# Sixteen-tile row groups, one semaphore per transfer and unrolled movers in the scaled matmul-add kernel

A Trainium2 kernel in Tile, reviewed for correctness before it was run.

## The reference

~~~python
import numpy as np
def setup_inputs():
    batch, m, k, n = 16, 512, 1024, 768
    return {
        "x": np.random.randn(batch, m, k).astype(np.float32),
        "weight": np.random.randn(k, n).astype(np.float32),
        "scale": np.float32(0.1),
        "add_value": np.random.randn(batch, m, n).astype(np.float32),
    }
def reference(x: np.ndarray, weight: np.ndarray, scale: float,
              add_value: np.ndarray) -> np.ndarray:
    return (scale * np.matmul(x, weight) + add_value).astype(np.float32)
import numpy as _np_drawn
_drawn = setup_inputs
def setup_inputs():
    _np_drawn.random.seed(67363958)
    return _drawn()
~~~

## The kernel before

This version passed the check below.

~~~python
from contextlib import ExitStack
import concourse.bass as bass
import concourse.tile as tile
from concourse import mybir
from concourse._compat import with_exitstack
P = 128
G = 8
X_SLOTS = 16
A_SLOTS = 32
CUT = 512
MM_BUFS = 4
XT_TILES = 4
VA_BUFS = 2
MOVE = 4
AHEAD = 4
STREAM = [
    ("x", 0, 4), ("w", 0, 4), ("w", 4, 4), ("x", 4, 4), ("a", 0, 8),
    ("x", 8, 4), ("x", 12, 4), ("a", 8, 8), ("x", 16, 8), ("a", 16, 8), ("x", 24, 8),
    ("a", 24, 8), ("x", 32, 8), ("m", 0, 4), ("o", 0, 8), ("o", 8, 8), ("a", 32, 8), ("x", 40, 4),
    ("x", 44, 4), ("a", 40, 8), ("x", 48, 8), ("o", 16, 8), ("o", 24, 8), ("a", 48, 4), ("a", 52, 4),
    ("x", 56, 4), ("x", 60, 4), ("a", 56, 8), ("o", 32, 8), ("o", 40, 8), ("o", 48, 8),
]
LAST = (56, 8)
MARKS = [15, 8, 7, 1]
@with_exitstack
def tile_matmul_scale_add_kernel(
    ctx: ExitStack,
    tc: tile.TileContext,
    x: bass.AP,
    weight: bass.AP,
    scale: float,
    add_value: bass.AP,
    out: bass.AP,
):
    nc = tc.nc
    bf16 = mybir.dt.bfloat16
    fp32 = mybir.dt.float32
    x_f = x.flatten_outer_dims()
    add_f = add_value.flatten_outer_dims()
    out_f = out.flatten_outer_dims()
    M, K = x_f.shape
    _, N = weight.shape
    T = M // P
    KC = K // (2 * P)
    KJ = 2 * KC
    x_v = x_f.rearrange("(g p t) k -> p g t k", p=P, t=G)
    add_v = add_f.rearrange("(g p t) n -> p g t n", p=P, t=G)
    out_v = out_f.rearrange("(g p t) n -> p g t n", p=P, t=G)
    w_v = weight.rearrange("(c p r) n -> p c (r n)", p=P, r=2)
    def rows(view, s, n):
        assert s // G == (s + n - 1) // G
        return view[:, s // G, s % G:s % G + n, :]
    const = ctx.enter_context(tc.tile_pool(name="const", bufs=1))
    psum = ctx.enter_context(
        tc.tile_pool(name="psum", bufs=1, space=bass.MemoryType.PSUM))
    xs = const.tile([P, X_SLOTS, K], fp32, name="xs")
    ao = const.tile([P, A_SLOTS, N], fp32, name="ao")
    w_bf = const.tile([P, KJ, N], bf16, name="w_bf")
    va = [const.tile([P, MOVE * KC, 4, 64], bf16, name=f"va{i}") for i in range(VA_BUFS)]
    xt = const.tile([P, XT_TILES, KC, P], fp32, name="xt")
    mm = psum.tile([P, MM_BUFS, 1024], fp32, name="mm")
    marks = const.tile([P, len(MARKS), 16 * len(MARKS)], fp32, name="marks")
    mark = tc.alloc_semaphore("mark")
    w_sem = [tc.alloc_semaphore(f"w{i}") for i in range(2)]
    x_sem = [tc.alloc_semaphore(f"x{i}") for i in range(X_SLOTS // MOVE)]
    a_sem, a_late = (tc.alloc_semaphore(n) for n in ("a", "a_late"))
    o_sem = [tc.alloc_semaphore(f"o{i}") for i in range(2)]
    by_act, by_pool, pool_go, turned, casts, done, made = (
        tc.alloc_semaphore(name)
        for name in ("by_act", "by_pool", "pool_go", "turned", "casts", "done", "made"))
    TURNED = MOVE * VA_BUFS
    MADE = TURNED + 2 + MM_BUFS - 2
    def slot(t):
        return (t + G) % A_SLOTS
    def sync_engine(eng):
        loads, stores, known = [], [], {}
        def need(sem, value):
            if known.get(sem, 0) < value:
                eng.wait_ge(sem, value)
                known[sem] = value
        for op, s, n in STREAM:
            last = s + n - 1
            if op == "m":
                for i, k in enumerate(MARKS):
                    eng.dma_start(marks[0:k, i, 0:16 * (i + 1)],
                                  w_v[0:k, 0, 0:16 * (i + 1)]).then_inc(mark, 16)
                continue
            if op == "w":
                dst = ao[:, s:s + n, :].rearrange("p (c r) n -> p c (r n)", r=2)
                move, sem = eng.dma_start(dst, w_v[:, s // 2:(s + n) // 2, :]), w_sem[s // 4]
            elif op == "x":
                k = s % X_SLOTS
                if last >= X_SLOTS:
                    moved = 8 * (last + 1 - X_SLOTS) // MOVE
                    need(by_act, moved)
                    need(by_pool, moved)
                    if n == 2 * MOVE:
                        eng.sem_inc(x_sem[k // MOVE + 1], 16)
                move = eng.dma_start(xs[:, k:k + n, :], rows(x_v, s, n))
                sem = x_sem[k // MOVE]
            elif op == "a":
                if loads:
                    need(a_sem, 16 * len(loads))
                if slot(s) == 0:
                    need(casts, KJ)
                if s >= A_SLOTS:
                    i = next(j for j, (a, b) in enumerate(stores) if a <= s - A_SLOTS < a + b)
                    need(o_sem[i % 2], 16 * (i // 2 + 1))
                move = eng.dma_start(ao[:, slot(s):slot(s) + n, :], rows(add_v, s, n))
                if s % G:
                    sem = a_late
                else:
                    sem = a_sem
                    loads.append((s, n))
            else:
                i = len(stores)
                if i > 1:
                    need(o_sem[i % 2], 16 * (i // 2))
                need(made, MADE + last + 1)
                move = eng.dma_start(rows(out_v, s, n), ao[:, slot(s):slot(s) + n, :])
                sem = o_sem[i % 2]
                stores.append((s, n))
            move.then_inc(sem, 16)
    def mover(eng, copy, parity, count, go=None):
        if go is None:
            eng.preload_act_table(mybir.ActivationFunctionType.Copy)
        with eng.Fori(16, 16 * (T // X_SLOTS) + 1, 16) as i:
            for q in range(X_SLOTS // MOVE):
                eng.wait_ge(x_sem[q], i)
                eng.wait_ge(turned, i + (4 * q - 12) if q < 3 else i)
                if go is not None:
                    eng.sem_inc(go, 1)
                k = MOVE * q
                src = xs[:, k:k + MOVE, :].rearrange("p i (c b k) -> p (i c) b k", b=4, k=64)
                for a in (parity, parity + 2):
                    for b in range(4):
                        copy(va[q % VA_BUFS][32 * b:32 * b + 32, :, a, :],
                             src[32 * a:32 * a + 32, :, b, :]).then_inc(count, 1)
    def vector_engine(eng):
        ao_g = ao.rearrange("p (g t) n -> p g t n", t=G)
        def cast_w(s, n):
            eng.wait_ge(w_sem[s // 4], 16)
            eng.tensor_copy(w_bf[:, s:s + n, :], ao[:, s:s + n, :]).then_inc(casts, n)
        def turn(move, half, moves=None):
            if half == 0:
                eng.wait_ge(by_act, moves)
                eng.wait_ge(by_pool, moves)
            q = 2 * half * KC
            eng.transpose(
                xt[:, 2 * half:2 * half + 2, :, :].rearrange("p i c m -> p (i c m)"),
                va[move % VA_BUFS][:, q:q + 2 * KC, :, :].bitcast(fp32).rearrange("p c a k -> p (c a k)"),
            ).then_inc(turned, 2)
        def finish(pair, at, products):
            eng.wait_ge(done, products)
            a = ao_g[:, at, 2 * pair:2 * pair + 2, :]
            q = 2 * (pair % 2)
            eng.scalar_tensor_tensor(
                a, mm[:, q:q + 2, 0:N], float(scale), a,
                op0=mybir.AluOpType.mult, op1=mybir.AluOpType.add).then_inc(made, 2)
        def group(i, at, last):
            eng.wait_ge(a_sem, i)
            for p in range(4):
                if p == 2 and not last:
                    eng.wait_ge(a_late, i)
                finish(p, at, i + (4 * p - 12) if p < 3 else i)
                if p < 2 or not last:
                    turn(1 if p < 2 else 0, p % 2, i + 8 if p == 2 else i)
        cast_w(0, 4)
        cast_w(4, 4)
        turn(0, 0, 8)
        turn(0, 1)
        with eng.Fori(16, 2 * T, 16) as i:
            group(i, bass.ds((i // 16) % (A_SLOTS // G), 1), False)
        s = slot(T - G) // G
        group(2 * T, slice(s, s + 1), True)
    def tensor_engine(eng):
        eng.sem_inc(turned, TURNED)
        eng.sem_inc(made, MADE)
        eng.sem_inc(a_late, 16 * (T // G - 2))
        eng.wait_ge(casts, KJ)
        with eng.Fori(TURNED + 2, TURNED + 2 + T, XT_TILES) as i:
            for q in range(XT_TILES):
                if q % 2 == 0:
                    eng.wait_ge(turned, i + q if q else i)
                    eng.wait_ge(made, i + q if q else i)
                for j in range(KJ):
                    x2 = xt[:, q, j // 2, :].bitcast(bf16).rearrange("p (m r) -> p r m", r=2)
                    for n0, n1 in ((0, CUT), (CUT, N)):
                        m = eng.matmul(
                            mm[:, q, n0:n1], x2[:, j % 2, :], w_bf[:, j, n0:n1],
                            start=(j == 0), stop=(j == KJ - 1))
                if q % 2:
                    m.then_inc(done, 4)
        eng.wait_ge(mark, 16 * len(MARKS))
    with tc.tile_critical(no_gpsimd_drain=True):
        sync_engine(nc.sync)
        mover(nc.scalar, nc.scalar.copy, 0, by_act)
        mover(nc.gpsimd, nc.gpsimd.tensor_copy, 1, by_pool, pool_go)
        vector_engine(nc.vector)
        tensor_engine(nc.tensor)
    s, n = LAST
    nc.sync.dma_start(rows(out_v, s, n), ao[:, slot(s):slot(s) + n, :])
_INS = ['x', 'weight', 'scale', 'add_value']
_OUTS = [((16, 512, 768), 'float32')]
_NUMBERS = {'scale': 0.10000000149011612}
def kernel(**inputs):
    import numpy as _np
    import concourse.bacc as _bacc
    import concourse.tile as _tile
    from concourse import mybir as _mybir
    from concourse.bass_utils import run_bass_kernel_spmd as _run
    nc = _bacc.Bacc("TRN2", target_bir_lowering=False, num_devices=1)
    arrays, args = {}, []
    for name in _INS:
        if name in _NUMBERS:
            args.append(_NUMBERS[name])
            continue
        a = _np.ascontiguousarray(inputs[name])
        if a.dtype.kind in "iu":
            a = a.astype(_np.int64)
        arrays[f"in_{name}_dram"] = a
        args.append(nc.dram_tensor(f"in_{name}_dram", a.shape, _mybir.dt.from_np(a.dtype), kind="ExternalInput").ap())
    for i, (shape, dtype) in enumerate(_OUTS):
        dt = _mybir.dt.from_np(_np.dtype(dtype))
        args.append(nc.dram_tensor(f"out_{i}_dram", shape, dt, kind="ExternalOutput").ap())
    with _tile.TileContext(nc) as tc:
        tile_matmul_scale_add_kernel(tc, *args)
    r = _run(nc, [arrays], core_ids=[0])
    got = tuple(r.results[0][f"out_{i}_dram"] for i in range(len(_OUTS)))
    return got[0]
~~~

## The change

The kernel computes `scale * x @ weight + add_value` on 64 row tiles, with hand-written semaphores inside one critical section. This version interleaves rows in groups of 16 so that transfers can span up to 16 tiles, and rewrites the transfer order as a compact string. Every transfer except the last gets its own semaphore, and `carriers` finds which transfers a consumer must await. The ScalarE, GpSimd and VectorE loops become straight-line code with computed waits, while the weights are staged in `ao` slots 16 to 23 so that the first two add loads need not wait for the casts.

~~~diff
--- before.py
+++ after.py
@@ -3,26 +3,25 @@
 import concourse.tile as tile
 from concourse import mybir
 from concourse._compat import with_exitstack
 P = 128
-G = 8
+G = 16
 X_SLOTS = 16
 A_SLOTS = 32
+W_SLOT = 16
 CUT = 512
 MM_BUFS = 4
 XT_TILES = 4
 VA_BUFS = 2
 MOVE = 4
-AHEAD = 4
-STREAM = [
-    ("x", 0, 4), ("w", 0, 4), ("w", 4, 4), ("x", 4, 4), ("a", 0, 8),
-    ("x", 8, 4), ("x", 12, 4), ("a", 8, 8), ("x", 16, 8), ("a", 16, 8), ("x", 24, 8),
-    ("a", 24, 8), ("x", 32, 8), ("m", 0, 4), ("o", 0, 8), ("o", 8, 8), ("a", 32, 8), ("x", 40, 4),
-    ("x", 44, 4), ("a", 40, 8), ("x", 48, 8), ("o", 16, 8), ("o", 24, 8), ("a", 48, 4), ("a", 52, 4),
-    ("x", 56, 4), ("x", 60, 4), ("a", 56, 8), ("o", 32, 8), ("o", 40, 8), ("o", 48, 8),
-]
-LAST = (56, 8)
-MARKS = [15, 8, 7, 1]
+STREAM = """
+    x0+4 w0+4 w4+4 x4+8 a0+8 a8+8 x12+4 x16+8 a16+16 x24+8 o0+8 x32+8 o8+8 a32+8 x40+8
+    a40+8 x48+8 o16+8 o24+8 a48+4 x56+8 a52+4 a56+8 o32+16 o48+4 o52+8 o60+4
+"""
+def transfers():
+    for word in STREAM.split():
+        s, n = word[1:].split("+")
+        yield word[0], int(s), int(n)
 @with_exitstack
 def tile_matmul_scale_add_kernel(
     ctx: ExitStack,
     tc: tile.TileContext,
@@ -40,8 +39,9 @@
     out_f = out.flatten_outer_dims()
     M, K = x_f.shape
     _, N = weight.shape
     T = M // P
+    MOVES = T // MOVE
     KC = K // (2 * P)
     KJ = 2 * KC
     x_v = x_f.rearrange("(g p t) k -> p g t k", p=P, t=G)
     add_v = add_f.rearrange("(g p t) n -> p g t n", p=P, t=G)
@@ -58,126 +58,111 @@
     w_bf = const.tile([P, KJ, N], bf16, name="w_bf")
     va = [const.tile([P, MOVE * KC, 4, 64], bf16, name=f"va{i}") for i in range(VA_BUFS)]
     xt = const.tile([P, XT_TILES, KC, P], fp32, name="xt")
     mm = psum.tile([P, MM_BUFS, 1024], fp32, name="mm")
-    marks = const.tile([P, len(MARKS), 16 * len(MARKS)], fp32, name="marks")
-    mark = tc.alloc_semaphore("mark")
-    w_sem = [tc.alloc_semaphore(f"w{i}") for i in range(2)]
-    x_sem = [tc.alloc_semaphore(f"x{i}") for i in range(X_SLOTS // MOVE)]
-    a_sem, a_late = (tc.alloc_semaphore(n) for n in ("a", "a_late"))
-    o_sem = [tc.alloc_semaphore(f"o{i}") for i in range(2)]
+    stream = list(transfers())
+    landed = [tc.alloc_semaphore(f"{op}{s}") for op, s, n in stream[:-1]]
     by_act, by_pool, pool_go, turned, casts, done, made = (
         tc.alloc_semaphore(name)
         for name in ("by_act", "by_pool", "pool_go", "turned", "casts", "done", "made"))
     TURNED = MOVE * VA_BUFS
-    MADE = TURNED + 2 + MM_BUFS - 2
-    def slot(t):
-        return (t + G) % A_SLOTS
+    MADE = TURNED + MM_BUFS
+    def carriers(op, s, n):
+        return [sem for (o, a, k), sem in zip(stream, landed)
+                if o == op and a < s + n and s < a + k]
+    def slots(op, s, n):
+        ring = X_SLOTS if op == "x" else A_SLOTS
+        k = s % ring
+        assert k + n <= ring
+        return slice(k, k + n)
+    def engine(eng):
+        known = {}
+        def need(sem, value):
+            if known.get(sem.num if hasattr(sem, "num") else id(sem), 0) < value:
+                eng.wait_ge(sem, value)
+                known[sem.num if hasattr(sem, "num") else id(sem)] = value
+        return need
+    def transfer(eng, op, s, n):
+        if op == "w":
+            dst = ao[:, W_SLOT + s:W_SLOT + s + n, :].rearrange("p (c r) n -> p c (r n)", r=2)
+            return eng.dma_start(dst, w_v[:, s // 2:(s + n) // 2, :])
+        if op == "x":
+            return eng.dma_start(xs[:, slots(op, s, n), :], rows(x_v, s, n))
+        if op == "a":
+            return eng.dma_start(ao[:, slots(op, s, n), :], rows(add_v, s, n))
+        return eng.dma_start(rows(out_v, s, n), ao[:, slots(op, s, n), :])
     def sync_engine(eng):
-        loads, stores, known = [], [], {}
-        def need(sem, value):
-            if known.get(sem, 0) < value:
-                eng.wait_ge(sem, value)
-                known[sem] = value
-        for op, s, n in STREAM:
-            last = s + n - 1
-            if op == "m":
-                for i, k in enumerate(MARKS):
-                    eng.dma_start(marks[0:k, i, 0:16 * (i + 1)],
-                                  w_v[0:k, 0, 0:16 * (i + 1)]).then_inc(mark, 16)
-                continue
-            if op == "w":
-                dst = ao[:, s:s + n, :].rearrange("p (c r) n -> p c (r n)", r=2)
-                move, sem = eng.dma_start(dst, w_v[:, s // 2:(s + n) // 2, :]), w_sem[s // 4]
-            elif op == "x":
-                k = s % X_SLOTS
-                if last >= X_SLOTS:
-                    moved = 8 * (last + 1 - X_SLOTS) // MOVE
-                    need(by_act, moved)
-                    need(by_pool, moved)
-                    if n == 2 * MOVE:
-                        eng.sem_inc(x_sem[k // MOVE + 1], 16)
-                move = eng.dma_start(xs[:, k:k + n, :], rows(x_v, s, n))
-                sem = x_sem[k // MOVE]
-            elif op == "a":
-                if loads:
-                    need(a_sem, 16 * len(loads))
-                if slot(s) == 0:
+        need = engine(eng)
+        for (op, s, n), sem in zip(stream, landed):
+            last = s + n
+            if op == "x" and last > X_SLOTS:
+                moved = 8 * -(-(last - X_SLOTS) // MOVE)
+                need(by_act, moved)
+                need(by_pool, moved)
+            if op == "a":
+                if s < W_SLOT + KJ <= A_SLOTS and last > W_SLOT:
                     need(casts, KJ)
                 if s >= A_SLOTS:
-                    i = next(j for j, (a, b) in enumerate(stores) if a <= s - A_SLOTS < a + b)
-                    need(o_sem[i % 2], 16 * (i // 2 + 1))
-                move = eng.dma_start(ao[:, slot(s):slot(s) + n, :], rows(add_v, s, n))
-                if s % G:
-                    sem = a_late
-                else:
-                    sem = a_sem
-                    loads.append((s, n))
-            else:
-                i = len(stores)
-                if i > 1:
-                    need(o_sem[i % 2], 16 * (i // 2))
-                need(made, MADE + last + 1)
-                move = eng.dma_start(rows(out_v, s, n), ao[:, slot(s):slot(s) + n, :])
-                sem = o_sem[i % 2]
-                stores.append((s, n))
-            move.then_inc(sem, 16)
+                    for old in carriers("o", s - A_SLOTS, n):
+                        need(old, 16)
+            if op == "o":
+                need(made, MADE + last)
+            transfer(eng, op, s, n).then_inc(sem, 16)
     def mover(eng, copy, parity, count, go=None):
+        need = engine(eng)
         if go is None:
             eng.preload_act_table(mybir.ActivationFunctionType.Copy)
-        with eng.Fori(16, 16 * (T // X_SLOTS) + 1, 16) as i:
-            for q in range(X_SLOTS // MOVE):
-                eng.wait_ge(x_sem[q], i)
-                eng.wait_ge(turned, i + (4 * q - 12) if q < 3 else i)
-                if go is not None:
-                    eng.sem_inc(go, 1)
-                k = MOVE * q
-                src = xs[:, k:k + MOVE, :].rearrange("p i (c b k) -> p (i c) b k", b=4, k=64)
-                for a in (parity, parity + 2):
-                    for b in range(4):
-                        copy(va[q % VA_BUFS][32 * b:32 * b + 32, :, a, :],
-                             src[32 * a:32 * a + 32, :, b, :]).then_inc(count, 1)
+        for q in range(MOVES):
+            for sem in carriers("x", MOVE * q, MOVE):
+                need(sem, 16)
+            if q >= VA_BUFS:
+                need(turned, TURNED + MOVE * (q - VA_BUFS + 1))
+            if go is not None:
+                eng.sem_inc(go, 1)
+            k = MOVE * q % X_SLOTS
+            src = xs[:, k:k + MOVE, :].rearrange("p i (c b k) -> p (i c) b k", b=4, k=64)
+            for a in (parity, parity + 2):
+                for b in range(4):
+                    copy(va[q % VA_BUFS][32 * b:32 * b + 32, :, a, :],
+                         src[32 * a:32 * a + 32, :, b, :]).then_inc(count, 1)
     def vector_engine(eng):
-        ao_g = ao.rearrange("p (g t) n -> p g t n", t=G)
+        need = engine(eng)
         def cast_w(s, n):
-            eng.wait_ge(w_sem[s // 4], 16)
-            eng.tensor_copy(w_bf[:, s:s + n, :], ao[:, s:s + n, :]).then_inc(casts, n)
-        def turn(move, half, moves=None):
-            if half == 0:
-                eng.wait_ge(by_act, moves)
-                eng.wait_ge(by_pool, moves)
+            for sem in carriers("w", s, n):
+                need(sem, 16)
+            eng.tensor_copy(w_bf[:, s:s + n, :], ao[:, W_SLOT + s:W_SLOT + s + n, :]).then_inc(casts, n)
+        def turn(pair):
+            move, half = divmod(pair, 2)
+            need(by_act, 8 * (move + 1))
+            need(by_pool, 8 * (move + 1))
+            if pair > 1:
+                need(done, 4 * (pair - 1))
             q = 2 * half * KC
             eng.transpose(
                 xt[:, 2 * half:2 * half + 2, :, :].rearrange("p i c m -> p (i c m)"),
                 va[move % VA_BUFS][:, q:q + 2 * KC, :, :].bitcast(fp32).rearrange("p c a k -> p (c a k)"),
             ).then_inc(turned, 2)
-        def finish(pair, at, products):
-            eng.wait_ge(done, products)
-            a = ao_g[:, at, 2 * pair:2 * pair + 2, :]
+        def finish(pair):
+            for sem in carriers("a", 2 * pair, 2):
+                need(sem, 16)
+            need(done, 4 * (pair + 1))
+            a = ao[:, slots("a", 2 * pair, 2), :]
             q = 2 * (pair % 2)
             eng.scalar_tensor_tensor(
                 a, mm[:, q:q + 2, 0:N], float(scale), a,
                 op0=mybir.AluOpType.mult, op1=mybir.AluOpType.add).then_inc(made, 2)
-        def group(i, at, last):
-            eng.wait_ge(a_sem, i)
-            for p in range(4):
-                if p == 2 and not last:
-                    eng.wait_ge(a_late, i)
-                finish(p, at, i + (4 * p - 12) if p < 3 else i)
-                if p < 2 or not last:
-                    turn(1 if p < 2 else 0, p % 2, i + 8 if p == 2 else i)
-        cast_w(0, 4)
-        cast_w(4, 4)
-        turn(0, 0, 8)
-        turn(0, 1)
-        with eng.Fori(16, 2 * T, 16) as i:
-            group(i, bass.ds((i // 16) % (A_SLOTS // G), 1), False)
-        s = slot(T - G) // G
-        group(2 * T, slice(s, s + 1), True)
+        for op, s, n in stream:
+            if op == "w":
+                cast_w(s, n)
+        turn(0)
+        turn(1)
+        for pair in range(T // 2):
+            finish(pair)
+            if pair + 2 < T // 2:
+                turn(pair + 2)
     def tensor_engine(eng):
         eng.sem_inc(turned, TURNED)
         eng.sem_inc(made, MADE)
-        eng.sem_inc(a_late, 16 * (T // G - 2))
         eng.wait_ge(casts, KJ)
         with eng.Fori(TURNED + 2, TURNED + 2 + T, XT_TILES) as i:
             for q in range(XT_TILES):
                 if q % 2 == 0:
@@ -190,17 +175,15 @@
                             mm[:, q, n0:n1], x2[:, j % 2, :], w_bf[:, j, n0:n1],
                             start=(j == 0), stop=(j == KJ - 1))
                 if q % 2:
                     m.then_inc(done, 4)
-        eng.wait_ge(mark, 16 * len(MARKS))
     with tc.tile_critical(no_gpsimd_drain=True):
         sync_engine(nc.sync)
         mover(nc.scalar, nc.scalar.copy, 0, by_act)
         mover(nc.gpsimd, nc.gpsimd.tensor_copy, 1, by_pool, pool_go)
         vector_engine(nc.vector)
         tensor_engine(nc.tensor)
-    s, n = LAST
-    nc.sync.dma_start(rows(out_v, s, n), ao[:, slot(s):slot(s) + n, :])
+    transfer(nc.sync, *stream[-1])
 _INS = ['x', 'weight', 'scale', 'add_value']
 _OUTS = [((16, 512, 768), 'float32')]
 _NUMBERS = {'scale': 0.10000000149011612}
 def kernel(**inputs):
~~~

## The check

The check is the build for the chip, then a run in the instruction-level simulator with its race detector on. The run must end, and the outputs must be finite and agree with the reference within bounds. The ways it can end:

A. it passes
B. a data race: two accesses to the same memory (SBUF, PSUM or DRAM) that nothing orders
C. a semaphore race: a wait that different increments can meet, or an increment or clear that is not ordered with a wait and can change what the wait sees
D. deadlock or hang: instructions wait on each other for ever, whether the build finds the cycle, the simulator stops, or the run times out
E. NaN or inf turns up in an output or on the way
F. wrong values: finite, but they differ from the reference by more than the check allows
G. a read of memory that was never written or still holds another tile's data, or an access out of bounds
H. the build refuses the kernel: no space, an operand or instruction that the hardware rules do not allow, or a check of the builder such as low-precision accumulation
I. the chip stops the program with an error

## The review, before the run

T = 64, KC = 4, KJ = 8, MOVES = 16, TURNED = 8, MADE = 12.

**Shapes and asserts.** No stream word crosses a multiple of 16, so the assert in `rows` holds; `o52+8` covers 52 to 59. No word crosses its ring: `x4+8` uses slots 4 to 11, `a16+16` uses 16 to 31, and `o60+4` uses 28 to 31. x, add and out share the row mapping, so G = 16 is consistent. The longest run is 16·768·4 = 48 KiB per partition. SBUF use is about 196 KiB, and less than before because `marks` is gone. 33 semaphores are allocated with distinct names, against the 256 on the core (the Trainium skill's overview), of which some are reserved.

**xs reuse.** `x16+8` overwrites tiles 0 to 7 and waits for `moved = 8 * ceil(8/4)` = 16 on both mover counts. Each mover adds 8 per move, so moves 0 and 1 are finished. `x24+8` waits for 32 and `x56+8` for 96, which also match.

**ao reuse.**
- Weights occupy slots 16 to 23, and `a8+8` ends at 15.
- `a16+16` meets `last > W_SLOT` and waits for `casts` = 8.
- `a32` waits for store o0 and `a40` for o8. `a48` and `a52` wait for o16, and `a56` for o24. Each of those stores is issued earlier.
- Stores wait for `made` ≥ 12 + last. PE adds 12 and each `finish` adds 2 for two tiles, so the count is exact.

**va, xt, mm.**
- Move q waits for `turned` ≥ 8 + 4(q−1), which means both turns of move q−2.
- `turn(pair)` waits for `done` ≥ 4(pair−1), so pair−2 has left `xt`.
- In PE trip r, q = 0 needs `turned` ≥ 10+4r. That is pair 2r turned: 8 + 2(2r+1).
- The same trip needs `made` ≥ 10+4r, which means pair 2r−2 has been evacuated. The q = 2 waits are 2 higher and fit in the same way.
- PE and VectorE hold different PSUM banks.

**Deadlock.** Sync's blocking points, in order:
- `x24` needs moves 2 and 3, hence turns 0 to 3, hence `finish(0)` and `finish(1)`, which use a0.
- `x32` needs `turned` ≥ 24, so turn 7 after `finish(5)`, which uses a8, already issued.
- `x40` needs turn 11 after `finish(9)`, which uses a16.
- `x48` needs turn 15 after `finish(13)`, also a16.
- `o24` needs `finish(15)`. Turn 16 comes before it and uses move 8 from x32, issued earlier.
- `x56` needs turn 19 after `finish(17)`, which uses a32.
- `o32+16` needs `made` ≥ 60. Turn 24 inside that span uses x48.
- `o52+8` needs turn 30 from x56 and adds a52 and a56.

Every prerequisite is issued earlier, so no cycle exists.

**Semaphore ambiguity, the least trusted place.** Before, movers waited on `turned` even for the first move, so PE's `sem_inc(turned, TURNED)` preceded every VectorE increment. Now moves 0 and 1 skip that wait, so PE's +8 is unordered with turns 0 and 1.

A mover's first wait is 12. Turn 2 follows `finish(0)`, which needs a matmul issued after PE's increment. VectorE alone can therefore supply only 4, and PE plus turn 0 gives 10. All three increments are required.

PE's first wait is 10. Its own 8 precedes that wait in program order, so turn 0 is required. No wait can be met by a wrong set, though a detector stricter than this could object. The other semaphores have ordered contributors, and each transfer semaphore has exactly one DMA.

**Wait elision.** `known` is per engine and keyed by `sem.num`. It is sound if numbers are distinct, because the semaphores only rise.

**Tail.** o32, o48 and o52 finish without a waiter inside the critical section. The earlier version likewise left its last two in-section stores unawaited. The last store stays outside the section, where Tile orders it after the section.

**Numerics and initialisation.** Casts, transpose, accumulation flags and the final fused operation are unchanged. Every slot read has been loaded and awaited.

Chances: A 84%, B 4%, C 5%, D 2%, E 0.5%, F 1.5%, G 1%, H 1.5%, I 0.5%.

Forecast: A.

## The result

The version was refused by the build.

~~~text
stores: the program may end before its outputs are written: each DMA to an output signals a semaphore, and the program waits for its last value: ['out_0_dram']
~~~

On a Trainium2 chip this version had given the right result.

## The repair

A later version passed the same check. Against the failing version:

~~~diff
--- before.py
+++ after.py
@@ -4,18 +4,19 @@
 from concourse import mybir
 from concourse._compat import with_exitstack
 P = 128
-G = 16
+BLOCKS = ((0, 24), (24, 24), (48, 16))
 X_SLOTS = 16
 A_SLOTS = 32
 W_SLOT = 16
 CUT = 512
 MM_BUFS = 4
 XT_TILES = 4
+LANES = 8
 VA_BUFS = 2
 MOVE = 4
 STREAM = """
-    x0+4 w0+4 w4+4 x4+8 a0+8 a8+8 x12+4 x16+8 a16+16 x24+8 o0+8 x32+8 o8+8 a32+8 x40+8
-    a40+8 x48+8 o16+8 o24+8 a48+4 x56+8 a52+4 a56+8 o32+16 o48+4 o52+8 o60+4
+    x0+4 w0+8 x4+8 a0+8 a8+8 x12+4 x16+8 a16+8 x24+8 a24+8 x32+8 o0+8 o8+8 a32+8 x40+8
+    a40+8 x48+8 x56+4 o16+8 o24+8 a48+4 x60+4 a52+4 a56+8 o32+16 o48+4 o52+8 o60+4
 """
 def transfers():
     for word in STREAM.split():
@@ -43,31 +44,36 @@
     MOVES = T // MOVE
     KC = K // (2 * P)
     KJ = 2 * KC
-    x_v = x_f.rearrange("(g p t) k -> p g t k", p=P, t=G)
-    add_v = add_f.rearrange("(g p t) n -> p g t n", p=P, t=G)
-    out_v = out_f.rearrange("(g p t) n -> p g t n", p=P, t=G)
-    w_v = weight.rearrange("(c p r) n -> p c (r n)", p=P, r=2)
+    def blocks(flat):
+        return [(s, g, flat[P * s:P * (s + g), :].rearrange("(p t) n -> p t n", t=g))
+                for s, g in BLOCKS]
+    x_v, add_v, out_v = blocks(x_f), blocks(add_f), blocks(out_f)
+    w_v = weight.rearrange("(p r) n -> p r n", p=P)
     def rows(view, s, n):
-        assert s // G == (s + n - 1) // G
-        return view[:, s // G, s % G:s % G + n, :]
+        for first, g, block in view:
+            if first <= s and s + n <= first + g:
+                return block[:, s - first:s - first + n, :]
+        raise ValueError((s, n))
     const = ctx.enter_context(tc.tile_pool(name="const", bufs=1))
     psum = ctx.enter_context(
         tc.tile_pool(name="psum", bufs=1, space=bass.MemoryType.PSUM))
     xs = const.tile([P, X_SLOTS, K], fp32, name="xs")
     ao = const.tile([P, A_SLOTS, N], fp32, name="ao")
     w_bf = const.tile([P, KJ, N], bf16, name="w_bf")
-    va = [const.tile([P, MOVE * KC, 4, 64], bf16, name=f"va{i}") for i in range(VA_BUFS)]
+    RUN = K // 4
+    va = [const.tile([P, MOVE, 4, RUN], bf16, name=f"va{i}") for i in range(VA_BUFS)]
     xt = const.tile([P, XT_TILES, KC, P], fp32, name="xt")
     mm = psum.tile([P, MM_BUFS, 1024], fp32, name="mm")
     stream = list(transfers())
-    landed = [tc.alloc_semaphore(f"{op}{s}") for op, s, n in stream[:-1]]
+    lanes = [tc.alloc_semaphore(f"lane{i}") for i in range(LANES)]
+    landed = [(lanes[i % LANES], 16 * (i // LANES + 1)) for i in range(len(stream) - 1)]
     by_act, by_pool, pool_go, turned, casts, done, made = (
         tc.alloc_semaphore(name)
         for name in ("by_act", "by_pool", "pool_go", "turned", "casts", "done", "made"))
     TURNED = MOVE * VA_BUFS
     MADE = TURNED + MM_BUFS
     def carriers(op, s, n):
-        return [sem for (o, a, k), sem in zip(stream, landed)
+        return [mark for (o, a, k), mark in zip(stream, landed)
                 if o == op and a < s + n and s < a + k]
     def slots(op, s, n):
         ring = X_SLOTS if op == "x" else A_SLOTS
@@ -77,14 +83,13 @@
     def engine(eng):
         known = {}
         def need(sem, value):
-            if known.get(sem.num if hasattr(sem, "num") else id(sem), 0) < value:
+            if known.get(id(sem), 0) < value:
                 eng.wait_ge(sem, value)
-                known[sem.num if hasattr(sem, "num") else id(sem)] = value
+                known[id(sem)] = value
         return need
     def transfer(eng, op, s, n):
         if op == "w":
-            dst = ao[:, W_SLOT + s:W_SLOT + s + n, :].rearrange("p (c r) n -> p c (r n)", r=2)
-            return eng.dma_start(dst, w_v[:, s // 2:(s + n) // 2, :])
+            return eng.dma_start(ao[:, W_SLOT + s:W_SLOT + s + n, :], w_v[:, s:s + n, :])
         if op == "x":
             return eng.dma_start(xs[:, slots(op, s, n), :], rows(x_v, s, n))
         if op == "a":
@@ -92,8 +97,10 @@
         return eng.dma_start(rows(out_v, s, n), ao[:, slots(op, s, n), :])
     def sync_engine(eng):
         need = engine(eng)
-        for (op, s, n), sem in zip(stream, landed):
+        for (op, s, n), (sem, mark) in zip(stream, landed):
             last = s + n
+            if mark > 16:
+                need(sem, mark - 16)
             if op == "x" and last > X_SLOTS:
                 moved = 8 * -(-(last - X_SLOTS) // MOVE)
                 need(by_act, moved)
@@ -103,7 +110,7 @@
                     need(casts, KJ)
                 if s >= A_SLOTS:
                     for old in carriers("o", s - A_SLOTS, n):
-                        need(old, 16)
+                        need(*old)
             if op == "o":
                 need(made, MADE + last)
             transfer(eng, op, s, n).then_inc(sem, 16)
@@ -112,14 +119,14 @@
         if go is None:
             eng.preload_act_table(mybir.ActivationFunctionType.Copy)
         for q in range(MOVES):
-            for sem in carriers("x", MOVE * q, MOVE):
-                need(sem, 16)
+            for mark in carriers("x", MOVE * q, MOVE):
+                need(*mark)
             if q >= VA_BUFS:
                 need(turned, TURNED + MOVE * (q - VA_BUFS + 1))
             if go is not None:
                 eng.sem_inc(go, 1)
             k = MOVE * q % X_SLOTS
-            src = xs[:, k:k + MOVE, :].rearrange("p i (c b k) -> p (i c) b k", b=4, k=64)
+            src = xs[:, k:k + MOVE, :].rearrange("p i (b k) -> p i b k", b=4)
             for a in (parity, parity + 2):
                 for b in range(4):
                     copy(va[q % VA_BUFS][32 * b:32 * b + 32, :, a, :],
@@ -127,23 +134,24 @@
     def vector_engine(eng):
         need = engine(eng)
         def cast_w(s, n):
-            for sem in carriers("w", s, n):
-                need(sem, 16)
-            eng.tensor_copy(w_bf[:, s:s + n, :], ao[:, W_SLOT + s:W_SLOT + s + n, :]).then_inc(casts, n)
+            for mark in carriers("w", s, n):
+                need(*mark)
+            for h in range(s, s + n, 4):
+                eng.tensor_copy(w_bf[:, h:h + 4, :], ao[:, W_SLOT + h:W_SLOT + h + 4, :]).then_inc(casts, 4)
         def turn(pair):
             move, half = divmod(pair, 2)
             need(by_act, 8 * (move + 1))
             need(by_pool, 8 * (move + 1))
             if pair > 1:
                 need(done, 4 * (pair - 1))
-            q = 2 * half * KC
+            pairs = va[move % VA_BUFS][:, 2 * half:2 * half + 2, :, :].bitcast(fp32)
             eng.transpose(
-                xt[:, 2 * half:2 * half + 2, :, :].rearrange("p i c m -> p (i c m)"),
-                va[move % VA_BUFS][:, q:q + 2 * KC, :, :].bitcast(fp32).rearrange("p c a k -> p (c a k)"),
+                xt[:, 2 * half:2 * half + 2, :, :].rearrange("p i c (a m) -> p i c a m", a=4),
+                pairs.rearrange("p i a (k c) -> p i c a k", c=KC),
             ).then_inc(turned, 2)
         def finish(pair):
-            for sem in carriers("a", 2 * pair, 2):
-                need(sem, 16)
+            for mark in carriers("a", 2 * pair, 2):
+                need(*mark)
             need(done, 4 * (pair + 1))
             a = ao[:, slots("a", 2 * pair, 2), :]
             q = 2 * (pair % 2)
@@ -159,6 +167,18 @@
             finish(pair)
             if pair + 2 < T // 2:
                 turn(pair + 2)
+    def matmul_again(eng, product, piece, weights, start, stop):
+        return eng.add_instruction(mybir.InstMatmult(
+            name=nc.get_next_instruction_name(),
+            engine=eng.engine,
+            ins=[eng.lower_ap(weights), eng.lower_ap(piece)],
+            outs=[eng.lower_ap(product)],
+            start_tensor_calc=start,
+            stop_tensor_calc=stop,
+            tile_size=(P, P),
+            tile_position=(0, 0),
+            ldweights=False,
+        ))
     def tensor_engine(eng):
         eng.sem_inc(turned, TURNED)
         eng.sem_inc(made, MADE)
@@ -170,10 +190,10 @@
                     eng.wait_ge(made, i + q if q else i)
                 for j in range(KJ):
                     x2 = xt[:, q, j // 2, :].bitcast(bf16).rearrange("p (m r) -> p r m", r=2)
-                    for n0, n1 in ((0, CUT), (CUT, N)):
-                        m = eng.matmul(
-                            mm[:, q, n0:n1], x2[:, j % 2, :], w_bf[:, j, n0:n1],
-                            start=(j == 0), stop=(j == KJ - 1))
+                    piece = x2[:, j % 2, :]
+                    flags = dict(start=(j == 0), stop=(j == KJ - 1))
+                    eng.matmul(mm[:, q, 0:CUT], piece, w_bf[:, j, 0:CUT], **flags)
+                    m = matmul_again(eng, mm[:, q, CUT:N], piece, w_bf[:, j, CUT:N], **flags)
                 if q % 2:
                     m.then_inc(done, 4)
     with tc.tile_critical(no_gpsimd_drain=True):
~~~

## Which parts matter

Each of these was run through the same check:

- only the part of the repair at lines 139 to 176 (from `q = 2 * half * KC`) of the failing version: was refused by the build ("AssertionError: transpose free size mismatch: AP[0] has 1024 elements per partition, AP[1] has 256 elements per partition /   line 222, in kernel: tile_matmul_scale_add_kernel(tc, *args) /   line 195, in tile_matmul_scale_add_kernel: vector_engine(nc.vector)")
- the repair without its part at lines 139 to 176 (from `q = 2 * half * KC`) of the failing version: was refused by the build ("IndexError: slice (Some(0), Some(8), None) for dimension 1 is out of range [0, 4] for [128, 4, 4, 256] /   line 218, in kernel: tile_matmul_scale_add_kernel(tc, *args) /   line 191, in tile_matmul_scale_add_kernel: vector_engine(nc.vector)")

## Why

**The fault.** In the failing version each transfer except the last gets a semaphore of its own:

`landed = [tc.alloc_semaphore(f"{op}{s}") for op, s, n in stream[:-1]]`

Each in-section store signals it through `transfer(eng, op, s, n).then_inc(sem, 16)`. The only code that waits on a store's semaphore is the reuse of an `ao` slot:

`for old in carriers("o", s - A_SLOTS, n):`

That line runs for the add loads with `s >= A_SLOTS`:
- `a32+8` waits for o0.
- `a40+8` waits for o8.
- `a48+4` and `a52+4` wait for o16.
- `a56+8` waits for o24.

No add load follows tile 63, so nothing reuses the slots of `o32+16`, `o48+4` and `o52+8`. Those three stores raise semaphores that no wait names. The closing `o60+4` is outside the critical section and carries no hand-made semaphore, as `LAST` did before. The message fits this: each store does signal, but the program does not wait for the value, and `out_0_dram` is the tensor written.

**Why the version before was accepted.** It did not literally wait for every last value either. Its seven in-section stores alternated on `o_sem[0]` and `o_sem[1]`, which end at 64 and 48. The highest waits were 48 and 32. So o40 and o48 had no wait in the printed code. Both semaphores were waited on at lower values, however.

**The repair.** The lines that bear on the message are `LANES = 8`, the `lanes` and `landed` lists, and in `sync_engine`:

`if mark > 16:` / `need(sem, mark - 16)`

The new stream has 27 in-section transfers over eight semaphores. Stores o32, o48 and o52 are entries 24, 25 and 26, so they fall on lanes 0, 1 and 2 with mark 64. Before each is issued, Sync waits for 48 on its lane. Every store semaphore therefore has a wait again.

No printed line waits for 64 on those lanes. Read literally, the repair satisfies the build check without adding a wait for the landing of the last three in-section stores. A direct cure would be to end `sync_engine` with `need(sem, 16)` for every `"o"` entry of `zip(stream, landed)`, which leaves out `o60+4`; the waits already made would be skipped by `known` (not run).

**Unrelated to the message.** `BLOCKS`, the new weight view, the single `w0+8`, the `va` and transpose layouts, the split casts and `matmul_again` touch no store's completion. The reordered loads do not change that the last three in-section stores have no successor in their slots.

**What the runs of parts decide.** Nothing about the stores. One part alone stopped at a transpose size mismatch, and the remainder without it stopped at an out-of-range slice. Each holds only half of the changed `va` layout, and both stopped inside the kernel function.

**Not settled.** The exact test of the check is not shown. "A store's semaphore that no wait names is refused" fits the three full versions. So would a test that relies on waits added outside the printed source for some semaphores only. The change of the `known` key from `sem.num` to `id(sem)` was not run apart. Had the numbers collided, needed waits would have been dropped, which the right result on the chip makes unlikely.

## On a chip

The chip gave the right result, so no harm was seen. The Trainium skill's page "DMA: Bandwidth & Descriptors" says that only a full completion count shows that data has landed, so in general a program that ends without it could leave an output unfinished. The same page says a DMA engine's semaphore write lands after that DMA engine's earlier writes; all these stores span 128 partitions and so use all 16 engines, so a wait for `o60+4` would probably cover the others, but that is an inference and was not tested.

## The review in hindsight

The review found the exact place and closed it wrongly: "o32, o48 and o52 finish without a waiter inside the critical section. The earlier version likewise left its last two in-section stores unawaited." The second sentence is true of the final values, but it does not show that the build would accept the new form.

The two cases differ in a way the code shows. The old `o_sem` pair was waited on repeatedly. The new semaphores of those three stores appear in no wait at all.

Listing every allocated semaphore beside its waits leaves three `landed` entries with an empty column, and they belong to the three stores that the review had already named. Its count of 33 semaphores was right; what it did not ask is whether the build demands a wait on each of those three. It then noted that `o60+4` stays after the section, asked for no wait on the other three, and gave H only 1.5%.

The remaining traces of slot reuse, `turned` and `made` are contradicted by nothing shown, and the chip's right result agrees with them.

## What to carry to other kernels

When shared, rotating semaphores are replaced by one per transfer, list each new semaphore with the wait that uses it. Waits that came from reusing a semaphore disappear, and the last stores are usually the ones whose buffers nothing reuses. Check separately that the program waits for every DMA to an output before it ends, because a build check may refuse it even when the chip's result is right. A similar gap in a version that passed does not show that the new form will be accepted.
